# A change to a kernel

A Trainium2 kernel in raw Bass. Each change is traced through the code before it is run; then its result is given, and at the end why.

## The inputs

From the reference program:

~~~python
D_MODEL = 1024
BATCH = 1
SEQ = 256
DEPTH = 2
N_MIXERS = 4
N_MEM = 256
EPS = 1e-6
NEG = -1e30
D_FF = ((8 * D_MODEL // 3 + 255) // 256) * 256
POOL_WINDOWS = (2, 4, 8, 16)
POOL_GROUP = D_MODEL // len(POOL_WINDOWS)
NSA_HEADS = 16
NSA_KV_HEADS = 4
NSA_HEAD_DIM = D_MODEL // NSA_HEADS
NSA_CMP_BLOCK = 32
NSA_CMP_STRIDE = 16
NSA_SEL_BLOCK = 64
NSA_N_SELECT = 16
NSA_WINDOW = 512
NSA_CMP_HIDDEN = 4 * NSA_HEAD_DIM
NSA_Q_BLOCK = 64
NSA_KV_WIDTH = NSA_KV_HEADS * NSA_HEAD_DIM
NSA_FORCE = 1e4
NSA_IN_WIDTH = D_MODEL + 6 * NSA_KV_WIDTH + 3 * NSA_HEADS
GLA_HEADS = 4
GLA_DK = D_MODEL // 2 // GLA_HEADS
GLA_DV = D_MODEL // GLA_HEADS
GLA_GATE_RANK = 16
GLA_TAU = 16.0
GLA_CHUNK = 64
GLA_IN_WIDTH = 2 * GLA_HEADS * GLA_DK + 2 * GLA_HEADS * GLA_DV + GLA_GATE_RANK
CONV_WIDTH = 31
XATTN_HEADS = 4
XATTN_HEAD_DIM = D_MODEL // XATTN_HEADS
F32 = jnp.float32
DEPTH_2 = 1
HEAD_DIM = 64
DIFF_HEADS = 4
DIFF_V_DIM = 2 * HEAD_DIM
DSA_HEADS = 4
DSA_LATENT = 128
def setup_inputs(seed=0):
    out = dict(first_inputs(seed))
    for name, value in second_inputs(seed + 1).items():
        if name != "x":
            out[name + "_2"] = value
    return out
def setup_inputs(seed=0):
    import zlib
    import numpy as np
    out = dict(_drawn_inputs(seed))
    spreads = {}
    factors = {'ffn1_norm': 3.989,
     'mix_norm': 3.039,
     'xattn_norm': 8.0,
     'mem_norm': 8.0,
     'ffn2_norm': 5.268,
     'pool_b': 2.711,
     'norm_mix_2': 4.531,
     'gate_b_2': 8.0,
     'diff_lambda_2': 6.101,
     'diff_subln_2': 8.0,
     'dsa_kv_norm_2': 8.0,
     'norm_mlp_2': 3.582}
    for name, (base, spread) in spreads.items():
        noise = np.random.default_rng([zlib.crc32(name.encode()), seed]).standard_normal(out[name].shape)
        drawn = base * np.exp(spread * noise) if base else spread * noise
        out[name] = __import__('jax').numpy.asarray(drawn.astype(out[name].dtype))
    for name, factor in factors.items():
        out[name] = (out[name] * factor).astype(out[name].dtype)
    return out
~~~

## The kernel

This version passes the check below. Parts that the changes do not touch are left out, as marked.

~~~python
import math
from contextlib import ExitStack
import numpy as np
import concourse.bass as bass
from concourse import mybir
F32 = mybir.dt.float32
F32R = mybir.dt.float32r
ALU = mybir.AluOpType
ACT = mybir.ActivationFunctionType
AX = mybir.AxisListType.X
P = 128
D = 1024
S = 256
T = S // P
# ... lines 15 to 17 left out
EPS = 1e-6
# ... lines 19 to 23 left out
N_CMP, CMP_BLOCK, CMP_STRIDE, CMP_HID = 15, 32, 16, 256
# ... lines 25 to 28 left out
LAM_INIT = 0.8 - 0.6 * math.exp(-0.3 * 0)
POOL_WINDOWS = (2, 4, 8, 16)
C_IDENT, C_FLIP, C_CAUSAL, C_CMP, C_VIS = 0, 128, 256, 512, 544
C_HOT, C_BAND, C_END = 546, 930, 930 + 4 * 384
# ... lines 33 to 41 left out
        end = n * CMP_STRIDE + CMP_BLOCK - 1
# ... lines 43 to 64 left out
    def next(self, slot):
        self.n[slot] += 1
        return self.n[slot]
# ... lines 68 to 70 left out
    def next(self, k=1):
        self.n += k
        return self.n
def build(nc, A, out):
    ds = bass.ds
    with ExitStack() as ctx:
        def sb(name, shape, dt=F32):
            return ctx.enter_context(nc.sbuf_tensor(name, shape, dt))
        def sem(name):
            return ctx.enter_context(nc.semaphore(name))
# ... lines 81 to 84 left out
        xn = sb("xn", [P, T, D])
# ... lines 86 to 90 left out
        gain = sb("gain", [P, 2, D])
        cst = sb("cst", [P, C_HOT])
        area = sb("area", [P, 14000])
        zero = sb("zero", [P, 512], F32R)
        small = sb("small", [P, 64])
        ps = ctx.enter_context(nc.psum_tensor("ps", [P, 8, 512], F32))
        ident = cst[:, C_IDENT:C_IDENT + 128]
        ssq, rstd = small[:, 0:2], small[:, 4:6]
# ... lines 99 to 104 left out
        stage_act, stage_dve = sem("stage_act"), sem("stage_dve")
        x_half = sem("x_half")
        x_in, mem_in, const_in, gain_in = sem("x_in"), [sem(f"mem_in{l}") for l in range(2)], sem("const_in"), [sem(f"gain_in{b}") for b in range(2)]
        zero_made, mix_in = sem("zero_made"), sem("mix_in")
        squared, rstd_made, rows_normed = sem("squared"), sem("rstd_made"), sem("rows_normed")
        rows_turned, aT_hi_made, aT_made = sem("rows_turned"), sem("aT_hi_made"), sem("aT_made")
        pool_step, dve_step = sem("pool_step"), sem("dve_step")
        act_evac, dve_evac = sem("act_evac"), sem("dve_evac")
        gate_half, silu_made, hid_made = sem("gate_half"), sem("silu_made"), sem("hid_made")
        hid_turned, hT_hi_made, hT_made = sem("hid_turned"), sem("hT_hi_made"), sem("hT_made")
        scored, maxed, exped, weighed = sem("scored"), sem("maxed"), sem("exped"), sem("weighed")
        probs_turned, probs_kept, pv_done = sem("probs_turned"), sem("probs_kept"), sem("pv_done")
        o_hi, o_kept = sem("o_hi"), sem("o_kept")
        cmp_scored, cmp_centred, cmp_exped, cmp_weighed = (sem(f"cmp_{n}") for n in ("scored", "centred", "exped", "weighed"))
        cmp_turned, cmp_kept = sem("cmp_turned"), sem("cmp_kept")
        cmp_hid_turned, cmp_hid_kept = sem("cmp_hid_turned"), sem("cmp_hid_kept")
# ... lines 121 to 127 stand in the diff
        branch_done, branch_kept, mask_row = sem("branch_done"), sem("branch_kept"), sem("mask_row")
        stored, relu_made, index_read = sem("stored"), sem("relu_made"), sem("index_read")
# ... lines 130 to 137 left out
        hsf = hs[:, :, :].rearrange("p t n -> p (t n)")
# ... lines 139 to 161 left out
        mod = area[:, 0:3072]
# ... lines 163 to 191 left out
        condT = area[:, 13952:13960]
# ... lines 193 to 201 stand in the diff
        ss8, var8, rstd8, minus_half8 = (small[:, c:c + 8] for c in (26, 34, 42, 50))
        dist_dram = nc.dram_tensor("dist_rows", (12, 384), F32, kind="Internal").ap()
        ada_dram = nc.dram_tensor("ada_sums", (12, P, 512), F32, kind="Internal").ap()
# ... lines 205 to 216 left out
        def program(e):
            for l in L:
# ... lines 219 to 225 left out
                else:
# ... lines 227 to 229 left out
                    e.project(A["nsa_w_o"][0])
# ... lines 231 to 242 stand in the diff
            e.sparse_inputs()
            e.latent()
            e.dsa(0)
# ... lines 246 to 253 stand in the diff
        @block.sync
        def _(sp):
# ... lines 256 to 286 left out
            class Sp:
                def norm(self, m, mem=False, turn=True, keep=False, modulate=False):
                    stages.next()
                def kv(self, l):
                    stages.next()
                    for c in range(4):
# ... lines 293 to 299 stand in the diff
                    wo = w_out.rearrange("(k p) n -> p k n", p=P)
# ... lines 301 to 334 left out
                        chunk(A["xattn_w_q"][l], 512 * c, 512, 2 * c)
# ... lines 336 to 342 stand in the diff
                def nsa_inputs(self):
# ... lines 344 to 362 left out
                def nsa_attend(self):
                    stages.next()
# ... lines 365 to 371 stand in the diff
                    stages.next()
# ... lines 373 to 428 left out
        def _(pool):
            stages, steps = Count(), Count()
            squares = Count()
            def enter():
                if stages.n:
                    pool.wait_ge(stage_act, stages.n)
                    pool.wait_ge(stage_dve, stages.n)
                stages.next()
            def load_gain(m):
                pool.dma_start(gain[:, m % 2, :], gains[m].unsqueeze(0).to_broadcast([P, D])).then_inc(gain_in[m % 2], 16)
# ... lines 439 to 442 left out
            def spread(to, row, done):
                pool.dma_start(to, row.unsqueeze(0).to_broadcast([P, row.shape[0]])).then_inc(done, 16)
# ... lines 445 to 459 left out
            class Pool:
                def norm(self, m, mem=False, turn=True, keep=False, modulate=False):
                    enter()
                    self.roots(m)
                def roots(self, m, load=True):
                    for t in range(T):
                        pool.wait_ge(squared, squares.next())
                        power(ssq[:, t:t + 1], rstd[:, t:t + 1], 1, D).then_inc(rstd_made, 1)
                        pool.wait_ge(rstd_made, 2 * m + t + 1)
                    if load and m + 1 < len(gains):
# ... lines 470 to 476 stand in the diff
                        pool.wait_ge(mask_row, 1)
                        spread(lam_in, A["diff_lambda_2"][0].rearrange("a d -> (a d)"), hot_in)
                def kv(self, l):
                    enter()
                    if l == 0:
# ... lines 482 to 488 stand in the diff
                        pool.dma_start(pool_s, A["pool_scale"][0].unsqueeze(0).to_broadcast([P, D])).then_inc(mix_in, 16)
                        pool.dma_start(area[:, 8192:8192 + 4 * 384], A["constants"][:, C_BAND:C_END]).then_inc(mix_in, 16)
                    if self.norms == 5:
                        load_mem()
                    if ada_sums.n < 3 * ada_each:
# ... lines 494 to 512 stand in the diff
                        .then_inc(pos_in, 16)
                    for to, v in ((w2k[:, :, 0:64], 0), (w2k[:, :, 64:128], 0), (w2v, 1)):
                        pool.dma_start(to, A["nsa_cmp_w2"][0, v].rearrange("(h p) n -> p h n", p=P)).then_inc(w2_in, 16)
                def nsa_compress(self):
# ... lines 517 to 529 stand in the diff
                        spread(bgate[:, t, :], A["gate_b_2"][0], gate_b_in)
                    pool.wait_ge(dist_out, 16)
                    load_skew(0)
                    spread(subln, A["diff_subln_2"][0], row_in)
                def diff_bias(self):
                    enter()
                def diff(self):
# ... lines 537 to 550 left out
                def dsa(self, t):
                    enter()
                def moba(self):
                    enter()
# ... lines 555 to 560 stand in the diff
            pool.memset(minus_half8, -0.5).then_inc(pool_step, 1)
            pool.wait_ge(pool_step, steps.next())
            pool.memset(minus_half, -0.5).then_inc(pool_step, 1)
            pool.memset(zero.bitcast(F32)[:, :], 0.0).then_inc(zero_made, 1)
            pool.wait_ge(pool_step, steps.next())
            program(Pool())
        @block.scalar
        def _(act):
# ... lines 569 to 571 left out
            def enter(updates_x=False):
                if stages.n:
                    act.wait_ge(stage_dve, stages.n)
                    act.wait_ge(stage_act, stages.n)
                stages.next()
                fresh[0] = updates_x
                x_updates.next(int(updates_x))
            fresh, x_updates = [False], Count()
            def leave():
                act.drain().then_inc(stage_act, 1)
            arrived = [0] * SLOTS
            def split(slot, n=None, doubled=False, transfers=2):
                if n is None:
                    n = uses.next(slot)
                if type(n) is int:
                    arrived[slot] += 16 * transfers
                    act.wait_ge(landed[slot], arrived[slot])
                else:
                    act.wait_ge(landed[slot], 32 * n + (arrived[slot] - 32 * uses.n[slot]))
                if not (type(n) is int and n == 1):
                    act.wait_ge(consumed[slot], n - 1)
                to, of = twice(slot) if doubled else (whi[:, slot, :], raw[:, slot, :])
                act.activation(to, of, ACT.Copy).then_inc(hi_ready[slot], 1)
# ... lines 595 to 613 left out
            def turned(banks):
                for b, at in enumerate(banks):
                    act.wait_ge(rows_turned, c_turned.next())
                    t, k = b // 2, 4 * (b % 2)
                    act.activation(aT_hi[:, k:k + 4, t * P:(t + 1) * P],
                                   ps[:, at, :].rearrange("p (k n) -> p k n", k=4), ACT.Copy).then_inc(aT_hi_made, 1)
            class Act:
                def norm(self, m, mem=False, turn=True, keep=False, modulate=False):
# ... lines 622 to 630 left out
                    for t in range(T):
# ... lines 632 to 635 left out
                        if mem and t:
                            act.wait_ge(squared, c_sq.n)
                        junk = hs[:, :, :].rearrange("p t n -> p (t n)") if mem else xn[:, t, :]
# ... lines 639 to 648 stand in the diff
                def squares(self, src, junk):
                    for t in range(T):
                        if t:
                            act.wait_ge(squared, c_sq.n)
                        act.activation(junk, src[:, t, :], ACT.Square, accum_out=ssq[:, t:t + 1]).then_inc(squared, 1)
                        c_sq.next()
                def kv(self, l):
# ... lines 656 to 662 left out
                    def square_rows(c):
                        if c == 0:
                            if l == 0:
                                act.wait_ge(x_in, 16 * T)
# ... lines 667 to 673 stand in the diff
# ... lines 674 to 676 left out
                    def first_half(i):
                        act.wait_ge(gate_half, fb + i + 1)
                        act.activation(hs[:, 0, 0:HI], ps[:, 4, 0:HI], ACT.Silu).then_inc(silu_made, 1)
                        act.wait_ge(consumed[1], db[1] + i + 1)
                        act.activation(hs[:, 1, 0:HI], ps[:, 5, 0:HI], ACT.Silu).then_inc(silu_made, 1)
                    def second_half(i):
                        act.wait_ge(hid_turned, fb + i + 1)
                        act.activation(hT_hi[:, 0:2, :], ps[:, 6, :], ACT.Copy).then_inc(hT_hi_made, 1)
# ... lines 685 to 700 left out
                    if mem:
                        turned((4, 5, 7, 6))
                    for s in range(4):
# ... lines 704 to 709 stand in the diff
                    split(2)
                    for b in range(4):
                        act.wait_ge(rows_turned, c_turned.next())
                        act.activation(aT_hi[:, 2 * b:2 * b + 2, :], ps[:, b, :], ACT.Copy).then_inc(aT_hi_made, 1)
# ... lines 714 to 720 left out
                def cross(self, l):
# ... lines 722 to 749 left out
# ... lines 750 to 756 stand in the diff
                    chunks(2, lambda c, b: act.drain())
                    leave()
# ... lines 759 to 791 left out
                def nsa_attend(self):
# ... lines 793 to 832 left out
# ... lines 833 to 846 stand in the diff
                        if c == 1:
                            return act.activation(iqT, ps[:, b, :].rearrange("p (k n) -> p k n", k=2), ACT.Copy)
                        if c == 7:
                            act.wait_ge(dist_out, 16)
# ... lines 851 to 853 left out
                        if c == 9:
                            return act.activation(av[:, 0, :], ps[:, b, :], ACT.Copy)
                        at = slice(512 * max(c - 1, 0), 512 * max(c - 1, 0) + 512)
# ... lines 857 to 862 stand in the diff
# ... lines 863 to 1013 left out
        def _(dve):
# ... lines 1015 to 1017 left out
            def enter():
                if stages.n:
                    dve.wait_ge(stage_dve, stages.n)
                    dve.wait_ge(stage_act, stages.n)
                stages.next()
            def leave():
                dve.drain().then_inc(stage_dve, 1)
            def step(ins):
                ins.then_inc(dve_step, 1)
                dve.wait_ge(dve_step, steps.next())
            def split(slot, n=None, doubled=False):
                if n is None:
                    n = uses.next(slot)
                dve.wait_ge(hi_ready[slot], n)
                if doubled:
                    hi, of = twice(slot)
                    lo = wlo[:, slot, :].rearrange("p (g a n) -> p g a n", a=2, n=64)
                else:
                    hi, of, lo = whi[:, slot, :], raw[:, slot, :], wlo[:, slot, :]
                dve.tensor_tensor(lo, of, hi, ALU.subtract).then_inc(lo_ready[slot], 1)
# ... lines 1038 to 1057 left out
            def ada_rows(m, n, ks):
                acc = ada_acc(m, n)
                for k in ks:
# ... lines 1061 to 1068 left out
                    else:
                        dve.wait_ge(ada_row, 7 * n + k)
                        ins = dve.scalar_tensor_tensor(out=acc, in0=w, scalar=condT[:, k:k + 1], in1=acc,
# ... lines 1072 to 1074 left out
            class Dve:
                def norm(self, m, mem=False, turn=True, keep=False, modulate=False):
                    enter()
                    self.norms = m
                    dve.wait_ge(gain_in[m % 2], 16 * (m // 2 + 1))
# ... lines 1080 to 1085 stand in the diff
                        dve.wait_ge(rstd_made, 2 * m + t + 1)
                        last = dve.scalar_tensor_tensor(out=to[:, t, :], in0=src[:, t, :], scalar=rstd[:, t:t + 1],
# ... lines 1088 to 1093 stand in the diff
                        split(0)
                    if turn:
                        self.lower_rows(range(4))
# ... lines 1097 to 1106 left out
                def lower_rows(self, banks):
                    for b, bank in enumerate(banks):
                        t, k = b // 2, 4 * (b % 2)
                        at = (slice(None), slice(k, k + 4), slice(t * P, (t + 1) * P))
                        lower(b, aT_hi[at], aT_lo[at], ps[:, bank, :].rearrange("p (k n) -> p k n", k=4))
                def kv(self, l):
                    enter()
                    def evac(c, b):
                        if c == 3:
                            self.lower_rows((2, 3, 6, 7))
                        if c < 2:
                            return dve.tensor_copy(kT[:, 4 * c + 2:4 * c + 4, :], ps[:, b + 1, :])
# ... lines 1119 to 1125 stand in the diff
                    def first_half(i):
                        for t in range(T):
                            dve.wait_ge(silu_made, 2 * (fb + i) + t + 1)
                            dve.tensor_tensor(hs[:, t, HI:2 * HI], hs[:, t, 0:HI], ps[:, 4 + t, HI:2 * HI], ALU.mult)\
                               .then_inc(hid_made, 1)
                    def second_half(i):
                        dve.wait_ge(hT_hi_made, fb + i + 1)
                        dve.tensor_tensor(hT_lo[:, 0:2, :], ps[:, 6, :].rearrange("p (k n) -> p k n", k=2),
                                          hT_hi[:, 0:2, :], ALU.subtract).then_inc(hT_made, 1)
                    plain = 0
                    if ada_sums.n < 3 * ada_each:
                        plain = ada_each
                        for i in range(ada_each):
# ... lines 1139 to 1143 left out
                            second_half(i)
                            split(2, ub[2] + i + 1)
# ... lines 1146 to 1157 stand in the diff
                    first_half(rounds - 1)
                    second_half(rounds - 1)
                    if mem:
# ... lines 1161 to 1165 left out
                    dve.wait_ge(consumed[3], done.n[3])
# ... lines 1167 to 1176 stand in the diff
                    dve.wait_ge(mix_in, 48)
                    step(dve.tensor_tensor(pool_b, pool_b, pool_s, ALU.mult))
# ... lines 1179 to 1181 left out
                    for b in range(4):
                        at = (slice(None), slice(2 * b, 2 * b + 2), slice(None))
# ... lines 1184 to 1197 left out
                def cross(self, l):
# ... lines 1199 to 1224 left out
                    out_lo(3)
# ... lines 1226 to 1238 stand in the diff
                            if gated:
                                y = hs[:, t, :]
                                step(dve.tensor_tensor(y, ps[:, b + t, :], out_gate[:, 512 * c:512 * c + 512], ALU.mult))
                                last = dve.tensor_tensor(at, at, y, ALU.add)
                            else:
                                last = dve.tensor_tensor(at, at, ps[:, b + t, :], ALU.add)
                            if t == 0 and c == 1:
                                last.then_inc(x_half, 1)
                        return last
                    chunks(2, evac)
                    leave()
# ... lines 1250 to 1294 left out
                def nsa_attend(self):
# ... lines 1296 to 1345 left out
                    out_lo(7)
# ... lines 1347 to 1367 stand in the diff
                        if c == 1:
# ... lines 1369 to 1371 left out
                        if c == 7:
                            dve.wait_ge(dist_out, 16)
# ... lines 1374 to 1380 left out
                            dve.wait_ge(gate_b_in, 32)
# ... lines 1382 to 1387 stand in the diff
                        if c in (4, 5, 7, 8):
                            self.index_top(t, TOPK // 16)
# ... lines 1390 to 1395 stand in the diff
                    w = P * (t + 1)
# ... lines 1397 to 1571 left out
                def mlp(self):
# ... lines 1573 to 1587 left out
                    self.mlp_turned(rounds - 1, fb)
# ... lines 1589 to 1594 stand in the diff
                                               out_gate.rearrange("p (c n) -> p c n", c=2), ALU.mult))
                        last = dve.tensor_tensor(x[:, t, :], x[:, t, :], y, ALU.add)
                        if t == 0:
                            last.then_inc(x_half, 1)
# ... lines 1599 to 1609 left out
        def _(pe):
# ... lines 1611 to 1613 left out
            def enter():
                if stages.n:
                    pe.wait_ge(stage_act, stages.n)
                    pe.wait_ge(stage_dve, stages.n)
                stages.next()
# ... lines 1619 to 1646 left out
            def turned(b):
                return [("T", 128 * j, 128, ps[:, b + j // 2, 256 * (j % 2):256 * (j % 2) + 256]) for j in range(4)]
            def bank():
                return half_of_banks(chunk_no.n)
            def turn_rows(normed=None, banks=range(4), some=range(4)):
                for b in some:
                    t = b // 2
                    if normed is not None and b % 2 == 0:
                        pe.wait_ge(rows_normed, normed + t + 1)
                    for k in range(4):
# ... lines 1657 to 1665 stand in the diff
                def kv(self, l):
                    if l == 0:
                        enter()
                    else:
                        pe.wait_ge(aT_made, c_turned.n)
                    for c in range(4):
                        if l and c == 1:
                            enter()
                        if c == 3:
# ... lines 1675 to 1681 stand in the diff
                    ub, fb = list(uses.n), c_ffn.n
                    def up(i):
                        for s in range(2):
                            pe.wait_ge(lo_ready[s], ub[s] + i + 1)
# ... lines 1686 to 1704 left out
                    def down(i, stop, slot=2):
# ... lines 1706 to 1711 left out
                        for t in range(T):
                            tok = slice(t * P, (t + 1) * P)
                            for c in range(2):
                                for k in range(2):
# ... lines 1716 to 1721 stand in the diff
# ... lines 1722 to 1724 left out
                    with pe.Fori(1, rounds) as i:
                        up(i)
                        down(i - 1, False)
# ... lines 1728 to 1734 stand in the diff
# ... lines 1735 to 1760 left out
                def cross(self, l):
# ... lines 1762 to 1796 left out
# ... lines 1797 to 1809 stand in the diff
                        b = bank()
                        if c == 2:
                            pe.wait_ge(pos_in, 16)
                            pe.wait_ge(dve_evac, chunk_no.n - 1)
# ... lines 1814 to 1848 left out
                def nsa_attend(self):
# ... lines 1850 to 1906 left out
                    for half in range(2):
# ... lines 1908 to 1925 stand in the diff
# ... lines 1926 to 2088 left out
                def mlp(self):
# ... lines 2090 to 2127 left out
                            last.then_inc(consumed[s], 1)
# ... lines 2129 to 2134 stand in the diff
                        down(i - 1, False)
                        turn(i)
# ... lines 2137 to 2152 left out
    A = {n: nc.dram_tensor(f"in_{n}", a.shape, F32, kind="ExternalInput").ap() for n, a in arrays.items()}
# ... lines 2154 to 2157 left out
~~~

## The check

Each version is built for the chip and then run in the instruction-level simulator with its race detector on. The run must end, and the outputs must be finite and agree with the reference within bounds. A version can fail by a data race, a semaphore race, a deadlock, NaN or inf, wrong values, a read of memory that it has not written, or a refusal by the build. The simulator fills memory that was never written with NaN and refuses most reads of bytes that still belong to an earlier tile. The race detector takes semaphore waits and drains, with what follows from them, as order. Queue order serves between TensorE's matmuls and transposes, except in the row-tile case below; on another engine it does not order a compute instruction's write after an earlier compute instruction's read, whatever the distance. It also counts as data races, when nothing orders them, two engines on one PSUM bank and 32-partition quadrant, reads included; two matmuls from different row tiles of one tiling mode into one bank and quadrant; and two Pool instructions in which different Q7 cores both read or both write the same 16 partitions, the cores being counted from each operand's start partition. A wait on an engine's compute instruction covers its earlier compute instructions. Most reads of SBUF or PSUM bytes last written under another tensor's name are refused, padding included.

## Change 1, to the kernel above

~~~diff
--- before.py
+++ after.py
@@ -121,7 +121,8 @@
         pos_in, w2_in, gelu_made, cmp_made = (sem(n) for n in ("pos_in", "w2_in", "gelu_made", "cmp_made"))
         cond_in, cond_made = sem("cond_in"), sem("cond_made")
         ada_landed, ada_used, ada_row, ada_out = sem("ada_landed"), sem("ada_used"), sem("ada_row"), [sem(f"ada_out{b}") for b in range(4)]
-        ada_in, ada_summed, ones_made = sem("ada_in"), sem("ada_summed"), sem("ones_made")
+        ada_in, ada_summed, ada_ready, mod_kept = sem("ada_in"), sem("ada_summed"), sem("ada_ready"), sem("mod_kept")
+        x_weighed, lam_made = sem("x_weighed"), sem("lam_made")
         hot_in, dist_made, dist_out, skew_in = (sem(n) for n in ("hot_in", "dist_made", "dist_out", "skew_in"))
         lam_summed, row_in, gate_b_in, bias_turned = (sem(n) for n in ("lam_summed", "row_in", "gate_b_in", "bias_turned"))
         summed, powered, index_scored, lat_kept = (sem(n) for n in ("summed", "powered", "index_scored", "lat_kept"))
@@ -193,9 +194,11 @@
         ada_each = 8
         def ada_acc(m, n):
             return gain[:, m % 2, 256 * (n % 4):256 * (n % 4) + 256]
-        ada_parts = area[:, 3072:6144].rearrange("p (c n) -> p c n", c=6)
-        ada_bias = area[:, 6144:9216]
-        ones = hsf[:, 0:P]
+        ada_parts = [area[:, c:c + 3072].rearrange("p (c n) -> p c n", c=6) for c in (3072, 9216)]
+        ada_bias = (area[:, 6144:7168], hsf)
+        ones = area[:, 13872:14000]
+        ssw, root_in, root_out = small[:, 2:4], small[:, 8:12], small[:, 12:16]
+        mod_order = (2, 3, 0, 1, 4, 5)
         hot, rel, dist_rows = area[0:33, 9216:9600], area[0:33, 9600:9612], area[0:12, 9728:10112]
         lam_in, lam_prod = area[:, 10240:10496], area[:, 10496:10624]
         neg_lam, lam2 = small[:, 60:61], small[:, 58:60]
@@ -231,12 +234,10 @@
                 e.norm(5 * l + 3)
                 e.query(l)
                 e.cross(l)
-                e.project(A["xattn_w_o"][l])
+                e.project(A["xattn_w_o"][l], part=0 if l else None)
                 e.norm(5 * l + 4)
-                e.ffn(A["ffn2_w_in"][l], A["ffn2_w_out"][l], mem=l == 0)
-            e.norm(10, turn=False, keep=True)
-            e.ada(0)
-            e.norm(11, modulate=True)
+                e.ffn(A["ffn2_w_in"][l], A["ffn2_w_out"][l], mem=l == 0, last=l == 1)
+            e.head()
             e.wide_inputs()
             e.diff_bias()
             e.diff()
@@ -246,8 +247,7 @@
             e.dsa(1)
             e.moba()
             e.merge()
-            e.project(A["w_o_2"][0], gated=True)
-            e.ada(1)
+            e.project(A["w_o_2"][0], gated=True, part=1)
             e.norm(12, modulate=True)
             e.mlp()
             e.norm(13, turn=False, keep=True)
@@ -293,7 +293,7 @@
                         chunk(A["xattn_w_kv"][l], 512 * c, 512, 2 * (c % 2))
                         if l == 0 and c < T:
                             sp.dma_start(x[:, c, :], A["x"][0, c * P:(c + 1) * P, :]).then_inc(x_in, 16)
-                def ffn(self, w_in, w_out, mem=False):
+                def ffn(self, w_in, w_out, mem=False, last=False):
                     stages.next()
                     rounds = FF // HI
                     wi = w_in.rearrange("(k p) n -> p k n", p=P)
@@ -336,7 +336,7 @@
                 def cross(self, l):
                     stages.next()
                     chunk(A["xattn_w_o"][l], 0, 512, 0)
-                def project(self, w, gated=False):
+                def project(self, w, gated=False, part=None):
                     stages.next()
                     for c in range(0 if gated else 1, 2):
                         chunk(w, 512 * c, 512, 2 * c)
@@ -365,7 +365,7 @@
                     chunk(A["nsa_w_o"][0], 0, 512, 0)
                 def skip(self, *_):
                     stages.next()
-                ada = diff_bias = diff = latent = dsa = skip
+                head = diff_bias = diff = latent = dsa = skip
                 def moba(self):
                     stages.next(2)
                 def wide_inputs(self):
@@ -470,7 +470,6 @@
                         load_gain(m + 1)
                     self.norms = m + 1
                     if m == 9:
-                        self.load_ada(0)
                         pool.dma_start(hot, A["constants"][0:33, C_HOT:C_HOT + 384]).then_inc(hot_in, 16)
                         pool.dma_start(rel[0:32], A["rel_bias_2"]).then_inc(hot_in, 16)
                         pool.memset(rel[32:33], NEG).then_inc(mask_row, 1)
@@ -482,7 +481,7 @@
                         pool.dma_start(condT, A["c_2"].rearrange("a (k p) -> p (a k)", p=P), allow_slow_non_contiguous=True)\
                             .then_inc(cond_in, 16)
                     self.roots(5 * l + 1)
-                def ffn(self, w_in, w_out, mem=False):
+                def ffn(self, w_in, w_out, mem=False, last=False):
                     enter()
                     if self.norms == 2:
                         pool.dma_start(pool_b, A["pool_b"][0].unsqueeze(0).to_broadcast([P, D])).then_inc(mix_in, 16)
@@ -494,19 +493,32 @@
                         store_ada(self.norms - 1, lambda: self.roots(5, load=False) if mem else None)
                         if mem:
                             load_gain(6)
+                    if last:
+                        load_gain(11)
+                        pool.wait_ge(dist_made, 2)
+                        pool.dma_start(dist_dram, dist_rows).then_inc(dist_out, 16)
                 def pool(self):
                     enter()
                 def query(self, l):
                     enter()
                 def cross(self, l):
                     enter()
-                def project(self, w, gated=False):
-                    enter()
-                    if gated:
-                        self.load_ada(1)
+                def project(self, w, gated=False, part=None):
+                    enter()
+                    if part == 0:
+                        pool.memset(ones, 1.0).then_inc(ada_ready, 1)
+                        self.load_ada(0)
                 def load_ada(self, part):
-                    pool.dma_start(ada_parts, ada_dram[6 * part:6 * part + 6].rearrange("c p n -> p c n")).then_inc(ada_in, 16)
-                    spread(ada_bias, A["ada_b_2"][0][3072 * part:3072 * part + 3072], ada_in)
+                    pool.dma_start(ada_parts[part], ada_dram[6 * part:6 * part + 6].rearrange("c p n -> p c n")).then_inc(ada_in, 16)
+                    for j in range(3):
+                        c = 3072 * part + 1024 * j
+                        pool.dma_start(ada_bias[part][32 * j:32 * j + 1, :], A["ada_b_2"][:, c:c + 1024]).then_inc(ada_in, 16)
+                    pool.wait_ge(ada_in, 64 * (part + 1))
+                    for j in range(3):
+                        pool.wait_ge(ada_ready, 1 + 3 * part + j)
+                        row = ada_parts[part][32 * j:32 * j + 1, 2 * j:2 * j + 2, :]
+                        pool.tensor_tensor(row, row, ada_bias[part][32 * j:32 * j + 1, :].rearrange("p (c n) -> p c n", c=2), ALU.add)\
+                            .then_inc(ada_ready, 1)
                 def nsa_inputs(self):
                     enter()
                     pool.dma_start(pos_rows, A["nsa_cmp_pos"][0].rearrange("v (j a) d -> (v j) (a d)", a=2))\
@@ -517,13 +529,22 @@
                     enter()
                 def nsa_attend(self):
                     enter()
-                def ada(self, part):
-                    enter()
-                    pool.memset(ones, 1.0).then_inc(ones_made, 1)
-                    pool.wait_ge(ones_made, part + 1)
-                    if part == 0:
-                        pool.wait_ge(dist_made, 2)
-                        pool.dma_start(dist_dram, dist_rows).then_inc(dist_out, 16)
+                def head(self):
+                    stages.next()
+                    for t in range(T):
+                        v, c = root_in[:, 2 * t:2 * t + 1], root_in[:, 2 * t + 1:2 * t + 2]
+                        pool.wait_ge(squared, squares.next())
+                        pool.tensor_scalar(v, ssq[:, t:t + 1], 1.0 / D, EPS, ALU.mult, ALU.add).then_inc(pool_step, 1)
+                        pool.wait_ge(pool_step, steps.next())
+                        pool.tensor_scalar(c, v, EPS, None, ALU.mult).then_inc(pool_step, 1)
+                        pool.wait_ge(pool_step, steps.next())
+                        pool.wait_ge(squared, squares.next())
+                        pool.tensor_tensor(c, c, ssw[:, t:t + 1], ALU.add).then_inc(pool_step, 1)
+                        pool.wait_ge(pool_step, steps.next())
+                        pool.tensor_tensor(root_out[:, 2 * t:2 * t + 2], root_in[:, 2 * t:2 * t + 2], minus_half8[:, 0:2], ALU.pow)\
+                            .then_inc(rstd_made, 2)
+                    pool.wait_ge(rows_normed, 24)
+                    load_gain(12)
                 def wide_inputs(self):
                     enter()
                     for t in range(T):
@@ -555,6 +576,7 @@
                     enter()
                 def merge(self):
                     enter()
+                    self.load_ada(1)
                 def mlp(self):
                     enter()
             load_gain(0)
@@ -639,10 +661,16 @@
                         act.activation(junk, src[:, t, :], ACT.Square, accum_out=ssq[:, t:t + 1])\
                            .then_inc(squared, 1)
                         c_sq.next()
+                    if m in (9, 12):
+                        for n, bank in enumerate((4, 5, 6, 7) if m == 9 else (6, 7, 2, 3)):
+                            self.keep_mod(6 * (m == 12) + n, bank)
                     if m == 0:
                         split(0)
                     if turn:
                         turned(range(4))
+                    if m == 12:
+                        self.keep_mod(10, 6)
+                        self.keep_mod(11, 7)
                     leave()
                     if m == 0:
                         split(1)
@@ -667,7 +695,7 @@
                             self.squares(x, hsf)
                     chunks(4, evac, after=square_rows)
                     leave()
-                def ffn(self, w_in, w_out, mem=False):
+                def ffn(self, w_in, w_out, mem=False, last=False):
                     enter(updates_x=True)
                     rounds = FF // HI
                     ub, db, fb = list(uses.n), list(done.n), c_ffn.n
@@ -704,6 +732,32 @@
                         done.n[s] += (rounds, rounds, rounds - 1, 1)[s]
                     next_slabs()
                     c_ffn.next(rounds)
+                    if last:
+                        act.wait_ge(dist_made, 1)
+                        act.activation(dist_rows, ps[0:12, 7, 0:384], ACT.Copy).then_inc(dist_made, 1)
+                        self.keep_mod(4, 4)
+                        self.keep_mod(5, 5)
+                    leave()
+                def keep_mod(self, n, bank):
+                    c = mod_order[n % 6]
+                    act.wait_ge(ada_summed, n + 1)
+                    act.activation(mod[:, 512 * c:512 * c + 512], ps[:, bank, :], ACT.Copy).then_inc(mod_kept, 1)
+                def head(self):
+                    act.wait_ge(stage_act, stages.n)
+                    stages.next()
+                    fresh[0] = False
+                    for t in range(T):
+                        if t == 0:
+                            act.wait_ge(x_half, x_updates.n)
+                            act.activation(hsf, x[:, t, :], ACT.Square, accum_out=ssq[:, t:t + 1]).then_inc(squared, 1)
+                        act.wait_ge(x_weighed, t + 1)
+                        act.wait_ge(squared, c_sq.next())
+                        if t:
+                            act.activation(hsf, x[:, t, :], ACT.Square, accum_out=ssq[:, t:t + 1]).then_inc(squared, 1)
+                            act.wait_ge(squared, c_sq.next())
+                        act.activation(hsf, xn[:, t, :], ACT.Square, accum_out=ssw[:, t:t + 1], scale=1.0 / 32).then_inc(squared, 1)
+                    c_sq.next()
+                    turned(range(4))
                     leave()
                 def pool(self):
                     enter(updates_x=True)
@@ -750,7 +804,7 @@
                     units.next(8)
                     groups.next(4)
                     leave()
-                def project(self, w, gated=False):
+                def project(self, w, gated=False, part=None):
                     enter(updates_x=True)
                     if gated:
                         turned(range(4))
@@ -833,14 +887,6 @@
                     units.next(32)
                     groups.next(8)
                     leave()
-                def ada(self, part):
-                    enter()
-                    if part == 0:
-                        act.wait_ge(dist_made, 1)
-                        act.activation(dist_rows, ps[0:12, 6, 0:384], ACT.Copy).then_inc(dist_made, 1)
-                        act.wait_ge(lam_summed, 2)
-                        act.activation(lam2, lam2, ACT.Exp).then_inc(dist_made, 1)
-                    leave()
                 def wide_inputs(self):
                     enter()
                     def evac(c, b):
@@ -857,6 +903,9 @@
                         act.wait_ge(dve_evac, chunk_no.n + 1)
                         return act.activation(bgate[:, :, at], bgate[:, :, at], ACT.Sigmoid)
                     def rectify(c):
+                        if c == 0:
+                            act.wait_ge(lam_summed, 2)
+                            act.activation(lam2, lam2, ACT.Exp).then_inc(lam_made, 1)
                         for turn, (at, t) in enumerate(((2, 1), (5, 0))):
                             if c == at:
                                 act.wait_ge(index_scored, turn + 1)
@@ -1080,6 +1129,7 @@
                     src = xn if mem else x
                     to = x if keep else xn
                     if modulate:
+                        dve.wait_ge(mod_kept, 8)
                         step(dve.scalar_tensor_tensor(out=gain[:, m % 2, :], in0=mod[:, 1024:2048], scalar=1.0,
                                                       in1=gain[:, m % 2, :], op0=ALU.add, op1=ALU.mult))
                     for t in range(T):
@@ -1088,6 +1138,7 @@
                                                         in1=gain[:, m % 2, :], op0=ALU.mult, op1=ALU.mult)
                         if modulate:
                             step(last)
+                            dve.wait_ge(mod_kept, 10)
                             last = dve.tensor_tensor(xn[:, t, :], xn[:, t, :], mod[:, 0:1024], ALU.add)
                         last.then_inc(rows_normed, 1)
                     if m == 0:
@@ -1119,7 +1170,7 @@
                         return dve.tensor_copy(vm[:, 1, 512 * (c - 2):512 * (c - 1)], ps[:, b + 1, :])
                     chunks(4, evac, after=lambda c: self.rows(5 * l + 1, x) if c == 1 else None)
                     leave()
-                def ffn(self, w_in, w_out, mem=False):
+                def ffn(self, w_in, w_out, mem=False, last=False):
                     enter()
                     rounds = FF // HI
                     ub, db, fb = list(uses.n), list(done.n), c_ffn.n
@@ -1146,12 +1197,20 @@
                             ada_rows(self.norms, n, range(3, KD))
                     if mem:
                         self.rows(5, xn)
-                    with dve.Fori(plain, rounds - 1) as i:
-                        split(0, ub[0] + i + 1)
-                        first_half(i)
-                        split(1, ub[1] + i + 1)
-                        second_half(i)
-                        split(2, ub[2] + i + 1)
+                    for begin, end in ((plain, 4), (4, rounds - 1)) if last else ((plain, rounds - 1),):
+                        if last and begin:
+                            g = gain[:, 1, :]
+                            dve.wait_ge(gain_in[1], 96)
+                            dve.wait_ge(gain_in[0], 96)
+                            dve.wait_ge(mod_kept, 2)
+                            step(dve.scalar_tensor_tensor(out=g, in0=mod[:, 1024:2048], scalar=1.0, in1=g, op0=ALU.add, op1=ALU.mult))
+                            step(dve.tensor_tensor(g, g, gain[:, 0, :], ALU.mult))
+                        with dve.Fori(begin, end) as i:
+                            split(0, ub[0] + i + 1)
+                            first_half(i)
+                            split(1, ub[1] + i + 1)
+                            second_half(i)
+                            split(2, ub[2] + i + 1)
                     for s in range(3):
                         uses.n[s] += rounds - 1
                     split(3)
@@ -1167,10 +1226,26 @@
                     for b in range(4):
                         t, c = b // 2, b % 2
                         at = x[:, t, 512 * c:512 * c + 512]
-                        last = dve.scalar_tensor_tensor(out=at, in0=ps[:, b, :], scalar=0.5, in1=at,
+                        made = dve.scalar_tensor_tensor(out=at, in0=ps[:, b, :], scalar=0.5, in1=at,
                                                         op0=ALU.mult, op1=ALU.add)
                         if b == 1:
-                            last.then_inc(x_half, 1)
+                            made.then_inc(x_half, 1)
+                        if last and c:
+                            step(made) if b == 3 else dve.wait_ge(x_half, 8)
+                            dve.tensor_tensor(xn[:, t, :], x[:, t, :], gain[:, 0, :], ALU.mult).then_inc(x_weighed, 1)
+                    leave()
+                def head(self):
+                    enter()
+                    dve.wait_ge(mod_kept, 4)
+                    for t in range(T):
+                        dve.wait_ge(rstd_made, 20 + 2 * (t + 1))
+                        step(dve.scalar_tensor_tensor(out=xn[:, t, :], in0=x[:, t, :], scalar=root_out[:, 2 * t + 1:2 * t + 2],
+                                                      in1=gain[:, 1, :], op0=ALU.mult, op1=ALU.mult))
+                        dve.tensor_tensor(xn[:, t, :], xn[:, t, :], mod[:, 0:1024], ALU.add).then_inc(rows_normed, 1)
+                    self.lower_rows(range(4))
+                    for t in range(T):
+                        dve.scalar_tensor_tensor(out=x[:, t, :], in0=x[:, t, :], scalar=root_out[:, 2 * t:2 * t + 1],
+                                                 in1=gain[:, 0, :], op0=ALU.mult, op1=ALU.mult).then_inc(rows_normed, 1)
                     leave()
                 def pool(self):
                     enter()
@@ -1226,13 +1301,16 @@
                     units.next(8)
                     groups.next(4)
                     leave()
-                def project(self, w, gated=False):
+                def project(self, w, gated=False, part=None):
                     enter()
                     if gated:
                         for b in range(4):
                             t, k = b // 2, 4 * (b % 2)
                             at = (slice(None), slice(k, k + 4), slice(t * P, (t + 1) * P))
                             lower(b, aT_hi[at], aT_lo[at], ps[:, b, :].rearrange("p (k n) -> p k n", k=4))
+                    if gated:
+                        dve.wait_ge(ada_ready, 7)
+                        dve.wait_ge(mod_kept, 6)
                     def evac(c, b):
                         for t in range(T):
                             at = x[:, t, 512 * c:512 * c + 512]
@@ -1347,21 +1425,6 @@
                     units.next(32)
                     groups.next(8)
                     leave()
-                def ada(self, part):
-                    enter()
-                    if part == 0:
-                        dve.wait_ge(hot_in, 48)
-                        for j in range(2):
-                            dve.tensor_tensor_reduce(lam_prod[:, 64 * j:64 * j + 64], lam_in[:, P * j:P * j + 64],
-                                                     lam_in[:, P * j + 64:P * j + P], 1.0, 0.0, ALU.mult, ALU.add,
-                                                     lam2[:, j:j + 1]).then_inc(lam_summed, 1)
-                        dve.wait_ge(dist_made, 3)
-                        step(dve.tensor_tensor(neg_lam, lam2[:, 1:2], lam2[:, 0:1], ALU.subtract))
-                        step(dve.tensor_scalar(neg_lam, neg_lam, -LAM_INIT, None, ALU.add))
-                    for c in range(6):
-                        dve.wait_ge(ada_summed, 6 * part + c + 1)
-                        dve.tensor_tensor(mod[:, 512 * c:512 * c + 512], ps[:, c, :], ada_bias[:, 512 * c:512 * c + 512], ALU.add)
-                    leave()
                 def wide_inputs(self):
                     enter()
                     def evac(c, b):
@@ -1382,6 +1445,10 @@
                         at = bgate[:, :, 512 * max(c - 1, 0):512 * max(c - 1, 0) + 512]
                         return dve.tensor_tensor(at, at, ps[:, b:b + 2, :], ALU.add)
                     def choose(c):
+                        if c == 1:
+                            dve.wait_ge(lam_made, 1)
+                            step(dve.tensor_tensor(neg_lam, lam2[:, 1:2], lam2[:, 0:1], ALU.subtract))
+                            step(dve.tensor_scalar(neg_lam, neg_lam, -LAM_INIT, None, ALU.add))
                         t = 1 if c < 6 else 0
                         if c in (3, 6):
                             self.index_sums(t)
@@ -1390,6 +1457,11 @@
                         if c in (5, 8):
                             step(dve.tensor_scalar(sel[t], work[t].rearrange("p (k n) -> p k n", n=P), -2.0e38, NEG,
                                                    ALU.is_gt, ALU.mult))
+                    dve.wait_ge(hot_in, 48)
+                    for j in range(2):
+                        dve.tensor_tensor_reduce(lam_prod[:, 64 * j:64 * j + 64], lam_in[:, P * j:P * j + 64],
+                                                 lam_in[:, P * j + 64:P * j + P], 1.0, 0.0, ALU.mult, ALU.add,
+                                                 lam2[:, j:j + 1]).then_inc(lam_summed, 1)
                     chunks(10, evac, after=choose)
                     leave()
                 def index_sums(self, t):
@@ -1589,6 +1661,7 @@
                     for s in range(4):
                         done.n[s] += (rounds + 1, rounds + 1, rounds - 1, rounds - 1)[s]
                     dve.wait_ge(consumed[1], done.n[1])
+                    dve.wait_ge(mod_kept, 12)
                     for t in range(T):
                         y = xn[:, t, :]
                         step(dve.tensor_tensor(y.rearrange("p (c n) -> p c n", c=2), ps[:, 2 * t:2 * t + 2, :],
@@ -1657,9 +1730,21 @@
                         f = 4 * (b % 2) + k
                         last = pe.transpose(ps[:, banks[b], P * k:P * k + P], xn[:, t, P * f:P * f + P], ident)
                     last.then_inc(rows_turned, 1)
+            def sum_parts(n, bank):
+                c = mod_order[n % 6]
+                pe.wait_ge(ada_ready, 4 if n < 6 else 7)
+                pe.matmul(ps[:, bank, :], ones, ada_parts[n // 6][:, c, :], start=True, stop=True).then_inc(ada_summed, 1)
             class Pe:
+                def head(self):
+                    enter()
+                    turn_rows(20)
+                    c_turned.next(4)
                 def norm(self, m, mem=False, turn=True, keep=False, modulate=False):
                     enter()
+                    if m == 12:
+                        pe.wait_ge(mod_kept, 10)
+                        sum_parts(10, 6)
+                        sum_parts(11, 7)
                     if turn:
                         turn_rows(2 * m)
                         c_turned.next(4)
@@ -1675,7 +1760,7 @@
                             turn_rows(2 * (5 * l + 1), (2, 3, 6, 7))
                             c_turned.next(4)
                         chunk(2 * (c % 2), 512, turned(bank()) if c < 2 else rows(bank()))
-                def ffn(self, w_in, w_out, mem=False):
+                def ffn(self, w_in, w_out, mem=False, last=False):
                     stages.next()
                     rows_ready = c_turned.n - 4
                     rounds = FF // HI
@@ -1716,6 +1801,8 @@
                                     last = parts(ps[:, 2 * t + c, :], hT_hi[:, k, tok], hT_lo[:, k, tok],
                                                  h[:, k, c, :], lw[:, k, c, :], False, stop and k == 1)
                         last.then_inc(consumed[slot], 1)
+                    if last:
+                        pe.wait_ge(mod_kept, 4)
                     up(0)
                     pe.wait_ge(act_evac, chunk_no.n)
                     pe.wait_ge(dve_evac, chunk_no.n)
@@ -1728,7 +1815,14 @@
                         turn(i)
                     if mem:
                         turn_rows(10, (4, 5, 7, 6), (0, 1, 2))
+                    if last:
+                        pe.wait_ge(hot_in, 48)
+                        pe.wait_ge(mask_row, 1)
+                        sum_parts(4, 4)
+                        pe.matmul(ps[0:12, 7, 0:384], rel, hot, start=True, stop=True).then_inc(dist_made, 1)
                     down(rounds - 1, True, 3)
+                    if last:
+                        sum_parts(5, 5)
                     for s in range(3):
                         uses.n[s] += rounds - s // 2
                     c_ffn.next(rounds)
@@ -1797,13 +1891,19 @@
                     values(3)
                     units.next(8)
                     groups.next(4)
-                def project(self, w, gated=False):
+                def project(self, w, gated=False, part=None):
                     enter()
                     if gated:
                         turn_rows()
                         pe.wait_ge(aT_made, c_turned.next(4))
                     for c in range(2):
                         chunk(2 * c, 512, rows(bank()))
+                    if part == 0:
+                        pe.wait_ge(act_evac, chunk_no.n - 1)
+                        pe.wait_ge(dve_evac, chunk_no.n - 1)
+                    if part is not None:
+                        for n, at in enumerate((6, 7, 2, 3) if part else (4, 5, 6, 7)):
+                            sum_parts(6 * part + n, at)
                 def nsa_inputs(self):
                     enter()
                     for c in range(6):
@@ -1908,18 +2008,10 @@
                         values(7, half)
                     units.next(32)
                     groups.next(8)
-                def ada(self, part):
-                    enter()
-                    if part == 0:
-                        pe.wait_ge(hot_in, 48)
-                        pe.wait_ge(mask_row, 1)
-                        pe.matmul(ps[0:12, 6, 0:384], rel, hot, start=True, stop=True).then_inc(dist_made, 1)
-                    pe.wait_ge(ones_made, part + 1)
-                    pe.wait_ge(ada_in, 32 * (part + 1))
-                    for c in range(6):
-                        pe.matmul(ps[:, c, :], ones, ada_parts[:, c, :], start=True, stop=True).then_inc(ada_summed, 1)
                 def wide_inputs(self):
-                    enter()
+                    stages.next()
+                    pe.wait_ge(aT_made, c_turned.n)
+                    pe.wait_ge(mod_kept, 6)
                     def index_scores(t):
                         w = P * (t + 1)
                         for h in range(8):
@@ -2129,6 +2221,7 @@
                     up(0)
                     for b in range(4):
                         pe.matmul(ps[:, b, :], zero[:, 0:P], zero[:, :], start=True, stop=False, skip_group_check=True)
+                    pe.wait_ge(mod_kept, 12)
                     turn(0)
                     with pe.Fori(1, rounds) as i:
                         up(i)
~~~

### Trace

1. The hunks, in order.
- Semaphores: `ones_made` goes; `ada_ready`, `mod_kept`, `x_weighed`, `lam_made` come.
- Views: `ada_parts` becomes `area` 3072:6144 and 9216:12288; `ada_bias` becomes `area` 6144:7168 and `hsf`; `ones` moves to `area[:, 13872:14000]`; `ssw`, `root_in`, `root_out` in `small` 2:4, 8:12, 12:16; `mod_order`.
- Program: `part` on `project`, `last` on `ffn`; `head()` replaces norm 10, `ada(0)`, norm 11; `ada(1)` goes.
- Sp: signatures; `head` is a skip.
- Pool: `load_ada(0)` and the `ones` memset move to `project(part=0)`; the last `ffn` loads gain 11 and stores `dist_rows`; `load_ada` adds bias rows; new `head`; `load_ada(1)` in `merge`.
- Act: `keep_mod` copies banks into `mod`; `dist_rows` from bank 7; new `head`; the `lam2` Exp moves to `rectify`.
- Dve: `mod_kept` waits; gain product in the last `ffn`; new `head`; the lambda work moves to `wide_inputs`.
- Pe: `sum_parts`; `head`; the `rel` matmul into bank 7; `wide_inputs` without `enter()`; a `mod_kept` wait in `mlp`.

2. Which layer runs `part=0`? The call is `part=0 if l else None`, so l=1 with DEPTH 2; `last=l == 1` likewise. The order is `project(part=0)`, norm 9, `ffn(last)`, `head`, later `merge`, `project(part=1)`, norm 12, `mlp`. Every engine counts `head` as one stage (Sp `skip`, Pool and Act `stages.next()`, Dve and Pe `enter()`), so the stage counts agree.

3. Does `ones` overlap a live view? `ones` spans columns 13872 to 13999. `condT = area[:, 13952:13960]` lies inside. `condT` is loaded in `kv` at l=0 and read by `ada_rows` under `if ada_sums.n < 3 * ada_each`: 24 sums at 8 per `ffn`, so the first three `ffn` calls, the last being ffn1 of layer 1. The memset comes later, behind Pool's `enter()` with `pool.wait_ge(stage_dve, stages.n)`, and Dve's `leave()` is a drain. Those reads precede the memset. The views at lines 163 to 191 are left out.

4. `ada_ready` for part 0. The memset gives 1. `load_ada(0)` issues four DMAs on `ada_in`, and waits for 64, the full count. j=0 waits 1, adds, gives 2; j=1 waits 2, gives 3; j=2 waits 3, gives 4. Pe waits 4 for n<6. Part 1: `ada_in` 128, waits 4, 5, 6, ends at 7, which Pe waits for at n≥6. One engine increments, in a chain.

5. Is the bias sum right? Bias columns 1024j to 1024j+1023 are added on partition 32j to chunks 2j, 2j+1. The matmul with `ones` sums all 128 partitions, so each bias enters once. The bias rows read are exactly those the DMAs wrote: partitions 0, 32, 64. The rearrange to `[1, 2, 512]` needs 1024 columns; `area[:, 6144:7168]` has 1024, and `hsf` serves as junk for a 1024-wide Square in the passing norm. Both inputs of each add start on the same partition, and all operands are SBUF, as GpSimd requires.

6. The three Pool adds against the Q7 rule. Counted from each operand's start partition, each add uses core 0 on a different 16-partition block (0, 32, 64). The earlier neighbour, the memset of `ones`, writes block 32:47 from core 2; the add at j=1 writes it from core 0. `pool.wait_ge(ada_ready, 1 + 3 * part + j)` orders them.

7. The later neighbours on Pool. After j=2 increments `ada_ready` to 4, Pool itself never waits for 4. The old `ada` closed with `pool.wait_ge(ones_made, part + 1)`; nothing replaces it here. The next Pool code is norm 9: `enter()`, then `pool.wait_ge(squared, ...)` and `power(ssq[:, t:t + 1], rstd[:, t:t + 1], 1, D)`, which works on `[128, 1]` columns from partition 0. There core 4 reads and writes partitions 64:79. The add at j=2 reads and writes partition 64 as core 0. Different cores both reading, or both writing, the same 16 partitions with nothing to order them is what the check counts, and the Trainium skill, GPSIMD Engine Reference, states that consecutive Pool instructions are no barrier between the cores. Adds j=0 and j=1 are covered by the waits for 2 and 3.

8. Does an indirect chain cover j=2? Pool's `enter()` in norm 9 waits on `stage_act` and `stage_dve` of the `project` stage. Act there runs `chunks(2, lambda c, b: act.drain())` and `leave()`. Dve waits on `ada_ready` only under `if gated`. Both depend on the projection chunks, which Pe issues before `sum_parts` and its `pe.wait_ge(ada_ready, 4 ...)`. The `squared` increments of norm 9 come from Act's Squares, which stand before `self.keep_mod(...)`, the first Act wait on `ada_summed`. No printed chain leads from the value 4 back to Pool before `power`. The body of `power` is left out. By contrast, part 1 has `dve.wait_ge(ada_ready, 7)` in the gated `project`, which reaches Pool through `stage_dve` before norm 12. Part 0 has no such line, so the add at j=2 and the first `power` of norm 9 are unordered: a data race.

9. Banks at `project(part=0)`. n=0..3 go to banks 4 to 7 after `act_evac` and `dve_evac` reach `chunk_no.n - 1`, so all but the last chunk are evacuated; `half_of_banks` is left out. Act copies them in norm 9 (`mod_kept` 1 to 4) while `turn_rows` writes banks 0 to 3. `pe.wait_ge(mod_kept, 4)` precedes `up(0)`, which reuses banks 4 and 5.

10. The last `ffn`. Dve waits `gain_in[1]` 96 (gains 1, 3, ..., 11) and `gain_in[0]` 96 (gains 0, ..., 10); `mod_kept` 2 means c=2,3, which is `mod[:, 1024:2048]`. Whether `sum_parts(4, 4)` is ordered after the last read of bank 4 depends on `turn`, which is left out. `dist_made` runs 1 (Pe), 2 (Act), then the Pool store.

11. `head` counts. Norms 0 to 9 leave `rstd_made` and `rows_normed` at 20. Pool adds 2 per t: 22, 24, matching `20 + 2 * (t + 1)`; norm 12 then waits 25, 26. Dve increments `rows_normed` to 21, 22 for `turn_rows(20)`, then 23, 24 for Pool's wait. `squared` rises four times, and Pool waits four. The second root is (mean((x·g10)²) + EPS·v)^-0.5 with scale 1/32 squared giving 1/1024, which equals the product of the two original roots.

12. Part 1. n=6..9 use c=2,3,0,1, so `mod_kept` 8 covers the scale and 10 the shift; n=10, 11 reuse banks 6, 7 after `pe.wait_ge(mod_kept, 10)`; `mlp` waits 12. These waits are all reachable.

13. Weighing. Counts and arithmetic close. The missing order of step 8 is structural, holds on every schedule, and is met at norm 9, before the bank questions of step 10. The run should stop on a data race between two Pool instructions on partitions 64:79.

Verdict before the run: it fails with a data race (chance of passing: 25 in 100).

### Result

The version failed with a data race.

~~~text
RaceCondition: Serialization hazard (Pool instruction with Q7 core 0 reading SBUF partitions 64-79 then Pool instruction with Q7 core 4 reading SBUF partitions 64-79): the earlier instruction is Pool instruction #96 and engine Pool is only synchronized with Pool instructions through #95 when the current instruction issues; two Q7 cores both reading, or both writing, the same 16 SBUF partitions at the same time can corrupt data and hang the Pool engine (seen on trn2 hardware). Make the Pool engine wait for the earlier instruction's completion before it issues the current one.
Earlier instruction:
I-1189 :  PL TensorTensor wait:S[ada_ready]>=3 out=[dt.float32@area_set+901120:[[14000, 1], [1, 1024]]] in=[dt.float32@area_set+901120:[[14000, 1], [1, 1024]], dt.float32@area_set+902144:[[14000, 1], [1, 1024]]] op=AluOpType.add  update:S[ada_ready]++1
Current instruction:
I-1193 :  PL TensorScalarPtr wait:S[squared]>=19 out=[dt.float32@small_set+34:[[64, 128], [1, 1]]] in=[dt.float32@small_set:[[64, 128], [1, 1]], 0.0009765625, 0.000001] op0=AluOpType.mult reverse0=False op1=AluOpType.add reverse1=False apply_transpose=False is_tensor_scalar_addr=False is_scalar_tensor_tensor=False is_tensor_tensor_scan=False negate_second_output=False  update:S[pool_step]++1
~~~

## Trying a fix

Step 7 found it. The message's TensorTensor behind `ada_ready >= 3` is the j=2 add of `load_ada(0)`, core 0 on partitions 64-79; the TensorScalarPtr behind `squared >= 19` is norm 9's first `power`. `load_ada` needs a closing wait for 4, or 7 for part 1.

~~~diff
--- before.py
+++ after.py
@@ -520,4 +520,5 @@
                         pool.tensor_tensor(row, row, ada_bias[part][32 * j:32 * j + 1, :].rearrange("p (c n) -> p c n", c=2), ALU.add)\
                             .then_inc(ada_ready, 1)
+                    pool.wait_ge(ada_ready, 4 + 3 * part)
                 def nsa_inputs(self):
                     enter()
~~~

The new wait follows the loop, so Pool holds the completion of the j=2 add before any later Pool instruction in both parts. The values 4 and 7 are reached by Pool's own earlier increments, so no deadlock arises and no count moves. The risk left is a second fault that the early stop hid: the area views or the bank reuse around left-out lines. The printed counts of `head` and `mod_kept` agree, which favours a pass. Chance of passing: 77 in 100.

The patched version passed the check.

The run confirms that ordering Pool behind the j=2 add cures the fault; the patched version was not run on a chip. It gives up only the overlap of that add with Pool's next instructions. "Or 7 for part 1" is not a need: step 8 shows that Dve's `dve.wait_ge(ada_ready, 7)` already reaches Pool before norm 12. That second wait adds order the printed code did not lack, and no run tested it alone.

## Why change 1 failed

The deciding rule comes from the check: two Q7 cores, counted from each operand's start partition, must not both read, or both write, the same 16 partitions unordered. In the passing kernel `load_ada` issued only DMAs, so `power` had no such add before it. The two instructions share no bytes; the message reports that such a pair can corrupt data and hang the Pool engine on trn2 hardware.

The trace in hindsight. Steps 7 and 8 decided it, and the message names the same pair.

Step 7 errs on two side points. That the old `ada` "closed with" its wait on `ones_made` and "nothing replaces it" is false. For part 0 the `dist_made` wait and the store followed that line. It guarded the memset, which the j=0 wait for `ada_ready` 1 now covers. "Pool itself never waits for 4" is also too strong: as step 4 lists, `load_ada(1)` waits for 4 at j=0, but that stands in `merge`, long after norm 9.

Step 7 took the height of `power` from its call, the body being left out as step 8 says, and the message confirms it. Steps 3, 9 and 10 rested on left-out views, `half_of_banks` and `turn`. The patched version leaves these alone and passes, which settles them for the simulator only.

To carry over. When a change adds Pool instructions on slices that start above partition 0 and chains them with a wait before each one, check that the last of them is also ordered before the next Pool instruction in which a different core reads, or writes, the same 16 partitions; a wait by Pool for the last increment gives that order. A wait by another engine counts only if a chain leads from it back to Pool.
